# A change to a kernel

A Trainium2 kernel in raw Bass. Each change is traced through the code before it is run; then its result is given, and at the end why.

## The inputs

From the reference program:

~~~python
D_MODEL = 1024
BATCH = 1
SEQ = 512
DEPTH = 1
CHUNK = 64
QBLK = 128
N_HEADS_A = 4
HEAD_DIM_A = 64
V_DIM_A = 2 * HEAD_DIM_A
ATTN_WIDTH = N_HEADS_A * V_DIM_A
CONV_WIDTH = D_MODEL // 2
CONV_K = 31
N_REL_BUCKETS = 32
REL_MAX_DIST = 128
N_GROUPS = 8
EXPERTS_PER_GROUP = 8
N_EXPERTS = N_GROUPS * EXPERTS_PER_GROUP
TOP_K = 2
D_EXPERT = D_MODEL // 2
MOE_BLK = 128
EPS = 1e-6
Q_COLS = N_HEADS_A * 2 * HEAD_DIM_A
K_COLS = N_HEADS_A * 2 * HEAD_DIM_A
V_COLS = ATTN_WIDTH
GLU_COLS = 2 * CONV_WIDTH
GATE_COLS = 2 * D_MODEL
IN_COLS = Q_COLS + K_COLS + V_COLS + GLU_COLS + GATE_COLS
kernel_name = "hybrid_diffattn_conformer_hmoe_block"
_drawn_inputs = setup_inputs
def setup_inputs(seed: int = 0) -> dict:
    key = jax.random.key(seed)
    ks = jax.random.split(key, 26)
    def nrm(k, shape, scale):
        return jax.random.normal(k, shape, jnp.float32) * scale
    L, D = DEPTH, D_MODEL
    return {
        "x": nrm(ks[0], (BATCH, SEQ, D), 1.0),
        "w_in": nrm(ks[1], (L, D, IN_COLS), D ** -0.5),
        "lambda_q1": nrm(ks[2], (L, HEAD_DIM_A), 0.1),
        "lambda_k1": nrm(ks[3], (L, HEAD_DIM_A), 0.1),
        "lambda_q2": nrm(ks[4], (L, HEAD_DIM_A), 0.1),
        "lambda_k2": nrm(ks[5], (L, HEAD_DIM_A), 0.1),
        "g_subln": 1.0 + nrm(ks[6], (L, V_DIM_A), 0.02),
        "rel_bias": nrm(ks[7], (N_REL_BUCKETS, N_HEADS_A), 0.2),
        "w_attn_up": nrm(ks[8], (L, ATTN_WIDTH, D), ATTN_WIDTH ** -0.5),
        "w_dw": nrm(ks[9], (L, CONV_K, CONV_WIDTH), CONV_K ** -0.5),
        "b_dw": nrm(ks[10], (L, CONV_WIDTH), 0.02),
        "g_conv_ln": 1.0 + nrm(ks[11], (L, CONV_WIDTH), 0.02),
        "b_conv_ln": nrm(ks[12], (L, CONV_WIDTH), 0.02),
        "w_conv_pw2": nrm(ks[13], (L, CONV_WIDTH, D), CONV_WIDTH ** -0.5),
        "b_conv_pw2": nrm(ks[14], (L, D), 0.02),
        "w_out": nrm(ks[15], (L, D, D), D ** -0.5),
        "g_mix": 1.0 + nrm(ks[16], (L, D), 0.02),
        "g_ffn": 1.0 + nrm(ks[17], (L, D), 0.02),
        "w_router_group": nrm(ks[18], (L, D, N_GROUPS), D ** -0.5),
        "b_router_group": nrm(ks[19], (L, N_GROUPS), 0.01),
        "w_router_expert": nrm(ks[20], (L, D, N_EXPERTS), D ** -0.5),
        "b_router_expert": nrm(ks[21], (L, N_EXPERTS), 0.01),
        "w_exp_gate": nrm(ks[22], (L, N_EXPERTS, D, D_EXPERT), D ** -0.5),
        "w_exp_up": nrm(ks[23], (L, N_EXPERTS, D, D_EXPERT), D ** -0.5),
        "w_exp_down": nrm(ks[24], (L, N_EXPERTS, D_EXPERT, D), D_EXPERT ** -0.5),
        "g_final": 1.0 + nrm(ks[25], (D,), 0.02),
    }
def setup_inputs(seed=0):
    import zlib
    import numpy as np
    out = dict(_drawn_inputs(seed))
    spreads = {}
    factors = {'g_subln': 10.534,
     'g_conv_ln': 13.082,
     'b_conv_ln': 13.62,
     'b_conv_pw2': 10.194,
     'b_router_group': 25.118,
     'b_router_expert': 30.363,
     'g_final': 7.924,
     'lambda_k2': 2.728,
     'g_ffn': 5.582}
    for name, (base, spread) in spreads.items():
        noise = np.random.default_rng([zlib.crc32(name.encode()), seed]).standard_normal(out[name].shape)
        drawn = base * np.exp(spread * noise) if base else spread * noise
        out[name] = __import__('jax').numpy.asarray(drawn.astype(out[name].dtype))
    for name, factor in factors.items():
        out[name] = (out[name] * factor).astype(out[name].dtype)
    return out
~~~

## The kernel

This version passes the check below. Parts that the changes do not touch are left out, as marked.

~~~python
import math
from contextlib import ExitStack
import numpy as np
import concourse.bass as bass
from concourse import mybir
F32 = mybir.dt.float32
I32 = mybir.dt.int32
U32 = mybir.dt.uint32
F32R = mybir.dt.float32r
ALU = mybir.AluOpType
ACT = mybir.ActivationFunctionType
X = mybir.AxisListType.X
P = 128
SEQ, D = 512, 1024
T = SEQ // P
KD = D // P
CHUNK = 64
HEADS, HD, VD = 4, 64, 128
CW = 512
KC = CW // P
# ... lines 21 to 24 left out
NE = GROUPS * EPG
DE = 512
BLK = 32
NG = P // BLK
NBUF = 3
LEAD = NBUF
STATIC = 4096.0
MAXPOS = 162
ROUNDS = MAXPOS // NBUF
HEAVY = 21
SPACED = 8
QCOLS = D // NG
# ... lines 37 to 47 left out
VEC, NVEC = {}, 0
# ... lines 49 to 60 left out
def places():
# ... lines 62 to 69 left out
        at = min((q for q in free if q % NBUF == c), key=lambda q: (abs(q // NBUF - (2 + 16 * x)), q))
# ... lines 71 to 88 left out
    at = np.concatenate([places(), np.arange(NBUF)])
# ... lines 90 to 120 left out
    tiles = [("vec", 0)]
# ... lines 122 to 158 left out
def conv_groups():
    done, groups = [0] * KC, []
# ... lines 161 to 173 left out
def block_kernel(nc, a, out):
# ... lines 175 to 177 left out
    with ExitStack() as ctx:
# ... lines 179 to 184 left out
        def ps(name, shape):
            return ctx.enter_context(nc.psum_tensor("ps_" + name, shape, F32))
        def sem(name):
            return ctx.enter_context(nc.semaphore(name))
# ... lines 189 to 223 left out
        def const(name, rows=P):
            at, w = CONST[name]
            return consts[0:rows, at:at + w]
        ident = const("ident")
# ... lines 228 to 241 left out
        xn = dense[:, 0:T * D].rearrange("p (t d) -> p t d", t=T)
# ... lines 243 to 255 left out
        def out_high(half, c, n=1):
            at = ((2048, 6144), (0, 4096))[half][c // 4] + c % 4 * NW
            return work_r[:, at:at + n * NW].rearrange("p (c n) -> p c n", n=NW)
        def out_weights(half):
            return w_o1 if half else ring[:, PLACE["o0"], :, :]
        def out_low(half):
            return w_o1_low if half else ring_r[:, PLACE["o0"], :, :]
        h2 = h2_sb[:, :, :].rearrange("p c s -> p (c s)").rearrange("p (t d) -> p t d", t=T)
# ... lines 264 to 268 left out
        onehot2 = working(2 * T * BLK).rearrange("p (t k s) -> p t k s", t=T, k=2)
        onehots = [working(T * BLK).rearrange("p (t s) -> p t s", t=T) for _ in range(NBUF)]
        rows_sb = working(QCOLS)
        hTb = working(QCOLS)
        gsig, act, actT = working(P), working(P), working(P)
        y_sb = [working(QCOLS) for _ in range(NBUF)]
        w_rows = [router_w[:, 0:SEQ], g_ffn[:, 0:SEQ], g_ffn[:, SEQ:2 * SEQ]]
        g_fin = weights[:, 0, 0:2, :].rearrange("p a n -> p (a n)")
        BUCKET = CONST["bucket"][0]
        NTABLE = MAXPOS + 3 * NE + 2
# ... lines 279 to 283 left out
        def h2T(t):
            return scratch[:, t * D:(t + 1) * D].rearrange("p (c s) -> p c s", s=P)
# ... lines 286 to 291 left out
        def late_temp(*shape, rows=P):
            return split_view(working(math.prod(shape))[0:rows], shape)
        NR = GROUPS + NE
        logits = split_view(g_ffn[:, 0:T * NR], (T, NR))
        sel = late_temp(T, GROUPS, EPG)
        hot_e = [split_view(onehot2.rearrange("p t k s -> p (t k s)"), (T, NE)), split_view(w_rows[2][:, 0:T * NE], (T, NE))]
        hot_sum = split_view(y_sb[1], (T, NE))
        hot_c = split_view(w_rows[2][:, T * NE:2 * T * NE], (T, NE))
        own, first_b = late_temp(MAXPOS, rows=NE), late_temp(P, rows=NE)
        row_key, cmp, perm, perm_t = (late_temp(NE, rows=NE) for _ in range(4))
        order_cmp, load_hot, nblk_b = (late_temp(NE, rows=NE) for _ in range(3))
        pair_a, ps_s, pair_b, pair_c = (ps(name, [P, 2, 512]) for name in ("pair_a", "scores", "pair_b", "pair_c"))
        bank = [pair_a[:, 0, :], pair_a[:, 1, :], pair_b[:, 0, :]]
        ps_t, ps_o, ps_oT = pair_b[:, 1, :], pair_c[:, 0, :], pair_c[:, 1, :]
        e1_inverse = ps_s[:, 0, 0:1]
        ln_rstd = ps_oT
        conv_sum = [ps_s[:, 0, :], ps_s[:, 1, :], ps_t[:, :], ps_o[:, :]]
        ps_gu, ps_actT = bank[0], bank[0][:, 2 * P:]
        ps_rows, ps_hTb = bank[1], bank[1][:, QCOLS:]
        ps_y, ps_second = ps_s[:, 0, :], ps_s[:, 1, :]
# ... lines 312 to 318 stand in the diff
        def add_rows(n):
            return x[:, :, n * P:(n + 1) * P]
        in_const, in_const2, in_small, in_bcast = sem("in_const"), sem("in_const2"), sem("in_small"), sem("in_bcast")
        in_x = [sem(f"in_x{t}") for t in range(T)]
        in_ring = [sem(f"in_ring{i}") for i in range(NRING)]
# ... lines 324 to 330 left out
        x_sq_s, table_set = sem("x_sq_s"), sem("table_set")
# ... lines 332 to 361 left out
        w_ready, loop_w = sem("w_ready"), sem("loop_w")
        sums_begun, sums_done, sums_added = sem("sums_begun"), sem("sums_done"), sem("sums_added")
        in_w = [sem(f"in_w{i}") for i in range(3)]
        gu_done, down_done = sem("gu_done"), sem("down_done")
        hot_b, rows_done, rows_ready = sem("hot_b"), sem("rows_done"), sem("rows_ready")
        hTb_done, hTb_ready = sem("hTb_done"), sem("hTb_ready")
        gsig_ready, act_ready = sem("gsig_ready"), sem("act_ready")
        actT_done, actT_ready = sem("actT_done"), sem("actT_ready")
        y_ready = sem("y_ready")
        listed, place_free = sem("listed"), sem("place_free")
        loop_v = sem("loop_v")
        in_gfin = sem("in_gfin")
        z_ready, z_sq, z_rms, fin_ready, out_done = sem("z_ready"), sem("z_sq"), sem("z_rms"), sem("fin_ready"), sem("out_done")
        col = [0]
        def cols(n):
            col[0] += n
            assert col[0] <= 512
            return small[:, col[0] - n:col[0]]
        ssq, rms, rstd = cols(T), cols(T), cols(T)
# ... lines 381 to 384 left out
        ssq3, rms3, rstd3 = cols(T), cols(T), cols(T)
        wts = cols(2 * T)
        dest = cols(2 * T)
        def small_temp(*shape, rows=P):
            return split_view(cols(math.prod(shape))[0:rows], shape)
# ... lines 390 to 392 left out
        ekey, rank_e, eblk, expert_r, blocks, used = (small_temp(1, rows=NE) for _ in range(6))
        unused, first_pos, turn_lo, turn_hi, rounds, own_turns = (small_temp(1, rows=NE) for _ in range(6))
        load_no, load_next, free_after = (small_temp(1, rows=NE) for _ in range(3))
        own_hot, ecmp = small_temp(NBUF, rows=NE), small_temp(SEQ // BLK, rows=NE)
        first_of, rank_of, steps_of, pos_of, slot_of = (small_temp(2 * T) for _ in range(5))
        steps = hot_c.rearrange("p t e -> p (t e)")[:, 0:2 * T * (SEQ // BLK)].rearrange("p (j n) -> p j n", j=2 * T)
# ... lines 399 to 405 stand in the diff
        chunk_src = {
            "glu_b": w_in[:, :, OG + CW:OG + 2 * CW], "glu_a": w_in[:, :, OG:OG + CW],
            "q": w_in[:, :, OQ:OQ + NW], "k": w_in[:, :, OK:OK + NW], "v": w_in[:, :, OV:OV + NW],
# ... lines 409 to 414 left out
        def static_expert(n):
            return slice(NE - 1 - n, NE - n)
# ... lines 417 to 433 left out
        def bank_of(kind, m):
            return bank[AT[kind, m] % NBANK]
# ... lines 436 to 438 left out
        def _(sp):
# ... lines 440 to 442 left out
            for name, rows in VEC_ROWS:
                src = {"g_mix": "g_mix", "b_pw2": "b_conv_pw2", "b_dw": "b_dw", "g_ln": "g_conv_ln",
                       "b_ln": "b_conv_ln", "g_sub": "g_subln"}[name]
                sp.dma_start(rows29[at:at + rows, :], ap(src)[0].rearrange("(r p) -> r p", p=P)).then_inc(in_small, 16)
                at += rows
            sp.dma_start(taps_row, ap("w_dw")[0]).then_inc(in_small, 16)
            sp.dma_start(rb_sb[:, :], ap("rel_bias")).then_inc(in_small, 16)
            for n, name in enumerate(CHUNKS):
# ... lines 451 to 460 left out
                if name == "glu_b":
                    sp.dma_start(consts[:, P:], ap("consts")[:, P:]).then_inc(in_const2, 16)
                    for j, lam in enumerate(("lambda_q1", "lambda_k1", "lambda_q2", "lambda_k2")):
# ... lines 464 to 475 left out
            def load_third(base, i, e):
                at = slice(base + 2 * i, base + 2 * i + 2) if isinstance(base, int) else bass.ds(base + 2 * i, 2)
# ... lines 478 to 484 left out
            def load_first(n, i):
                if n:
                    sp.wait_ge(in_w[i], 16 * n)
                load_third(6 * n, i, slice(expert_of(n), expert_of(n) + 1))
            sp.wait_ge(scores_done, STEPS)
            sp.dma_start(w_o1, w_out[:, :, NW:D]).then_inc(in_o1, 16)
# ... lines 491 to 506 left out
            def load_values(n):
                e = sp.value_load(expert_at[0:1, bass.ds(n, 1)], min_val=0, max_val=NE - 1)
                base = sp.value_load(base_at[0:1, bass.ds(n, 1)], min_val=0, max_val=6 * (NBUF - 1))
                free = sp.value_load(free_at[0:1, bass.ds(n, 1)], min_val=1, max_val=MAXPOS)
                return bass.ds(e, 1), base, free
            def load_gate_up(n, e, base, free):
                sp.wait_ge(in_w[0], 16 * n)
                sp.wait_ge(gu_done, free)
                sp.sem_inc(place_free, 1)
# ... lines 516 to 520 left out
                sp.wait_ge(in_w[2], 16 * n)
                load_third(base, 2, e)
            n_loads = sp.value_load(loads_i, min_val=NBUF + 1, max_val=NE)
            with sp.Fori(NBUF, n_loads) as n:
# ... lines 525 to 535 stand in the diff
        def _(pool):
            pool.memset(pad[:, :, 0:TAPS - 1], 0.0).then_inc(pad_zero, 1)
            def split(n):
                name, j = PIECES[n]
# ... lines 540 to 549 left out
            for n in range(len(PIECES)):
# ... lines 551 to 554 left out
                if n == 3:
                    pool.wait_ge(bias_out, 16)
                    for h in range(HEADS):
                        row = bias_dram[h, 0:SEQ]
                        pool.dma_start(strip[:, h, :],
                                       bass.AP(tensor=row.tensor, offset=row.offset, ap=[[1, P], [1, SEQ]]))\
# ... lines 561 to 564 left out
            def wide_part(name, j, high, n, low):
                pool.wait_ge(high, n)
                at = slice(j * P, (j + 1) * P)
                pool.tensor_tensor(wide_low[name][:, :, at], chunk(name)[:, :, at], wide_high[name][:, :, at].bitcast(F32),
                                   ALU.subtract).then_inc(low, 1)
            def out_part(q):
                half, c = q // 4, q % 4 * 2
                pool.wait_ge(out_w_high, q + 1)
                pool.tensor_tensor(out_low(half)[:, c:c + 2, :], out_weights(half)[:, c:c + 2, :],
                                   out_high(half, c, 2).bitcast(F32), ALU.subtract).then_inc(out_w_low, 1)
# ... lines 575 to 590 left out
        def _(act_e):
            n_link = [0]
            def link(ins):
                n_link[0] += 1
                ins.then_inc(link_s, 1)
                act_e.wait_ge(link_s, n_link[0])
            act_e.dma_start(consts[:, 0:P], ap("consts")[:, 0:P]).then_inc(in_const, 16)
            act_e.wait_ge(eps_set, 1)
            act_e.activation(rms[:, 0:1], eps_col, ACT.Sqrt, bias=eps_col).then_inc(table_set, 1)
            act_e.wait_ge(table_set, 1)
            for t in range(T):
                if t % 2 == 0:
                    act_e.wait_ge(in_x[t + 1], 16)
                    act_e.activation(xn[:, t + 1, :], x[:, t + 1, :], ACT.Square, scale=D ** -0.5,
# ... lines 605 to 608 left out
                act_e.activation(rms[:, t:t + 1], ssq[:, t:t + 1], ACT.Sqrt, bias=eps_col).then_inc(x_rms, 1)
            def copy_bias():
                act_e.wait_ge(rb_done, 1)
                act_e.activation(scratch[0:HEADS, 0:512], ps_s[0:HEADS, 0, :], ACT.Copy).then_inc(rb_ready, 1)
                act_e.activation(scratch[0:HEADS, 512:640], ps_s[0:HEADS, 1, 0:P], ACT.Copy).then_inc(rb_ready, 1)
# ... lines 614 to 620 left out
            for c in range(KD):
                tile_ready(act_e, "xT", c)
                act_e.activation(hT[:, c, :], bank_of("xT", c)[:, :], ACT.Copy,
                                 scale=vec[:, VEC["g_mix"] + c:VEC["g_mix"] + c + 1]).then_inc(hT_high, 1)
# ... lines 625 to 654 left out
            def exps(s):
                act_e.wait_ge(max_ready, s + 1)
                n = P * (s % T + 1)
                for m in range(2):
                    j = 2 * (s % 2) + m
                    dst = ps_s[:, 1, 0:n] if m else e_sb[:, s % 2, 0:n]
                    act_e.activation(dst, ps_s[:, m, 0:n], ACT.Exp,
                                     bias=nmax[:, j:j + 1], accum_out=esum[:, 2 * s + m:2 * s + m + 1])\
# ... lines 663 to 669 left out
            def keep_o(s):
# ... lines 671 to 674 left out
                act_e.activation(osq_junk[:, s % 2, :], ps_o[:, 0:P], ACT.Square,
                                 scale=VD ** -0.5, accum_out=osq[:, s:s + 1]).then_inc(o_sq, 1)
            def silu(c):
                act_e.wait_ge(ln_ready, c + 1)
                act_e.activation(conv[:, c, :], conv[:, c, :], ACT.Silu,
                                 scale=vec[:, VEC["g_ln"] + c:VEC["g_ln"] + c + 1],
                                 bias=vec[:, VEC["b_ln"] + c:VEC["b_ln"] + c + 1]).then_inc(u_ready, 1)
            for s in range(STEPS + 1):
# ... lines 683 to 694 left out
                if s == 7:
                    for c in range(KC):
# ... lines 697 to 699 left out
                        act_e.activation(sq2[:, c % 2, :], conv[:, c, :], ACT.Square, scale=CW ** -0.5)\
                            .then_inc(sq_ready, 1)
                if s == 9:
                    tile_ready(act_e, "var", 0)
                    act_e.activation(ln, bank_of("var", 0)[:, :], ACT.Sqrt, bias=eps_col)\
# ... lines 705 to 708 left out
            act_e.activation(orms, osq, ACT.Sqrt, bias=eps_col).then_inc(o_rms, 1)
# ... lines 710 to 713 left out
            def wide_high_part(name, j, high):
                chunk_ready(act_e, name)
                at = slice(j * P, (j + 1) * P)
                act_e.activation(wide_high[name][:, :, at], chunk(name)[:, :, at], ACT.Copy).then_inc(high, 1)
            def out_high_part(q):
                half, c = q // 4, q % 4 * 2
                if half:
# ... lines 721 to 726 left out
                act_e.activation(out_high(half, c, 2), out_weights(half)[:, c:c + 2, :], ACT.Copy).then_inc(out_w_high, 1)
# ... lines 728 to 737 left out
            for h in range(HEADS):
                tile_ready(act_e, "oT", h)
                act_e.activation(oT_hi[:, h, :], bank_of("oT", h)[:, :], ACT.Copy, scale=gsub).then_inc(oT_high, 1)
# ... lines 741 to 761 left out
            for t in range(T):
                tile_out(act_e, "out", 2 * t)
                tile_out(act_e, "out", 2 * t + 1)
                act_e.activation(h2[:, t, :], x[:, t, :], ACT.Square, scale=D ** -0.5,
                                 accum_out=ssq2[:, t:t + 1]).then_inc(x2_sq, 1)
                act_e.wait_ge(x2_sq, t + 1)
                act_e.activation(rms2[:, t:t + 1], ssq2[:, t:t + 1], ACT.Sqrt, bias=eps_col).then_inc(x2_rms, 1)
# ... lines 769 to 777 left out
            act_e.activation(d_e, d_e, ACT.Exp).then_inc(e_exp, 1)
            def copy_rows(p):
                act_e.wait_ge(rows_done, p + 1)
                act_e.activation(rows_sb, ps_rows[:, 0:QCOLS], ACT.Copy).then_inc(rows_ready, 1)
# ... lines 782 to 794 stand in the diff
            rows_to_block(0)
            position(0, 0)
            position(1, 1)
            for done, banks, rows in ((d_done, ps_d, d_list), (w_done, ps_w, w_list)):
                for k in range(2):
                    act_e.wait_ge(done, k + 1)
# ... lines 801 to 816 stand in the diff
            def link(ins):
                n_link[0] += 1
                ins.then_inc(link_v, 1)
                dve.wait_ge(link_v, n_link[0])
            dve.memset(small[:, 511:512], EPS).then_inc(eps_set, 1)
            def square_x(t):
                dve.wait_ge(in_x[t], 16)
                dve.tensor_tensor_reduce(out=xn[:, t, :], in0=x[:, t, :], in1=x[:, t, :], scale=1.0 / D, scalar=0.0,
# ... lines 825 to 846 left out
            for j in range(2):
                dve.tensor_tensor_reduce(out=lam_in[:, 2 * j, :], in0=lam_in[:, 2 * j, :], in1=lam_in[:, 2 * j + 1, :],
                                         scale=1.0, scalar=0.0, op0=ALU.mult, op1=ALU.add,
# ... lines 850 to 883 left out
            def add_bias(s):
# ... lines 885 to 887 left out
                link(dve.tensor_tensor(
                    ps_s[:, :, 0:n], ps_s[:, :, 0:n],
                    strip[:, h, SEQ - n:SEQ].unsqueeze(1).to_broadcast([P, 2, n]), ALU.add))
                dve.tensor_reduce(nmax[:, 2 * (s % 2):2 * (s % 2) + 2], ps_s[:, :, 0:n], X, ALU.max, negate=True)\
# ... lines 892 to 972 left out
            for t in range(T):
                dve.wait_ge(in_x[t], 32)
                for half in range(2):
                    tile_ready(dve, "out", 2 * t + half)
                    xs = x[:, t, half * NW:(half + 1) * NW]
                    dve.tensor_tensor(xs, xs, bank_of("out", 2 * t + half)[:, :], ALU.add)\
                        .then_inc(copied("out", 2 * t + half), 1)
# ... lines 980 to 983 left out
                dve.scalar_tensor_tensor(out=h2[:, t, :].rearrange("p (c q) -> p c q", c=KD),
# ... lines 985 to 990 left out
            lg = ps_s[:, 0, 0:T * NR].rearrange("p (t n) -> p t n", n=NR)
# ... lines 992 to 1011 left out
            for k, hot in enumerate((hot_1, hot_2)):
# ... lines 1013 to 1015 left out
            pos8 = const("pos").unsqueeze(1).to_broadcast([P, 2 * T, BLK])
            pos4 = const("pos").unsqueeze(1).to_broadcast([P, T, BLK])
            ranks = ps_ranks[:, 0:T * NE].rearrange("p (t e) -> p t e", t=T)
            numbers, ones_e = const("block", NE), const("ones", NE)
            def static_places():
                at = slice(NE - NBUF, NE)
                link(dve.scalar_tensor_tensor(out=static_at, in0=hot_sum[:, :, at], scalar=STATIC, in1=ranks[:, :, at],
                                              op0=ALU.mult, op1=ALU.add))
            def static_onehot(p):
                pos = const("pos_static").unsqueeze(1).to_broadcast([P, T, BLK])
                dve.tensor_tensor(onehots[p], over(static_at[:, :, NBUF - 1 - p], BLK), pos,
                                  ALU.is_equal).then_inc(hot_b, 1)
            def rank_experts():
# ... lines 1029 to 1034 left out
                link(dve.tensor_scalar(ecmp, numbers[:, 0:SEQ // BLK], float(BLK), ps_t[0:NE, 0:1], ALU.mult, ALU.is_lt))
                dve.tensor_reduce(eblk, ecmp, X, ALU.add).then_inc(ranks_in, 1)
            def count_turns():
                dve.wait_ge(ranked, 1)
                link(dve.tensor_tensor(blocks, ps_tables[0:NE, 16:17], const("blocks_min", NE), ALU.max))
                link(dve.tensor_scalar(used, blocks, 1.0, None, ALU.min))
                link(dve.tensor_scalar(perm_t, ps_tables[0:NE, 128:128 + NE], const("opposite", NE), None, ALU.is_equal))
                link(dve.tensor_copy(expert_r, ps_tables[0:NE, 17:18]))
                dve.tensor_scalar(nblk_b, ones_e[:, 0:NE], blocks, None, ALU.mult).then_inc(nblk_ready, 1)
            def place_turns():
                link(dve.tensor_scalar(unused, used, -UNUSED, UNUSED, ALU.mult, ALU.add))
                dve.wait_ge(turns_done, 1)
                link(dve.tensor_reduce(rounds, ps_tables[0:NE, 0:NBUF], X, ALU.max))
                link(dve.tensor_tensor(own_hot, ps_tables[0:NE, 0:NBUF], const("class_of", NE), ALU.mult))
                link(dve.tensor_reduce(own_turns, own_hot, X, ALU.add))
                link(dve.tensor_scalar(own_turns, own_turns, -1.0, rounds, ALU.mult, ALU.add))
                link(dve.tensor_scalar(turn_lo, own_turns, const("movable", NE), ps_tables[0:NE, 8:9], ALU.mult, ALU.add))
# ... lines 1052 to 1055 left out
            def list_loads():
# ... lines 1057 to 1061 left out
                link(dve.tensor_scalar(order_cmp, ps_tables[0:NE, 192:192 + NE], first_pos, None, ALU.is_lt))
                link(dve.tensor_reduce(load_no, order_cmp, X, ALU.add))
                link(dve.tensor_scalar(load_next, load_no, 1.0, None, ALU.add))
                dve.tensor_scalar(load_hot, numbers[:, 0:NE], load_no, used, ALU.is_equal, ALU.mult).then_inc(tables_in, 1)
# ... lines 1066 to 1071 stand in the diff
                for k in range(2):
                    link(dve.tensor_tensor(hot_c, hot_e[k], ranks, ALU.mult))
                    link(dve.tensor_reduce(rank_of.rearrange("p (t k) -> p t k", k=2)[:, :, k], hot_c, X, ALU.add))
                    link(dve.tensor_tensor(hot_c, hot_e[k],
                                           ps_tables[:, 64:64 + NE].unsqueeze(1).to_broadcast([P, T, NE]), ALU.mult))
                    link(dve.tensor_reduce(first_of.rearrange("p (t k) -> p t k", k=2)[:, :, k], hot_c, X, ALU.add))
                link(dve.tensor_scalar(slot_of, rank_of, 1.0 / BLK, None, ALU.mult))
                link(dve.tensor_tensor(steps, over(slot_of, SEQ // BLK),
                                       const("block")[:, 0:SEQ // BLK].unsqueeze(1).to_broadcast([P, 2 * T, SEQ // BLK]),
# ... lines 1081 to 1085 left out
                link(dve.scalar_tensor_tensor(out=slot_of, in0=steps_of, scalar=-float(BLK), in1=rank_of,
                                              op0=ALU.mult, op1=ALU.add))
                link(dve.scalar_tensor_tensor(out=dest, in0=pos_of, scalar=float(BLK), in1=slot_of,
                                              op0=ALU.mult, op1=ALU.add))
                dve.tensor_scalar(dest, dest, -float(BLK * LEAD), None, ALU.add).then_inc(loop_v, 1)
# ... lines 1091 to 1098 left out
                link(dve.tensor_tensor(w_tk[:, :, 1], w_tk[:, :, 0], d_e, ALU.mult))
            def spread(rows, values, made):
                for k in range(2):
                    one = values.rearrange("p (t k) -> p t k", k=2)[:, :, k]
# ... lines 1103 to 1113 stand in the diff
                dve.wait_ge(loop_w, 3 * p + 1)
                dve.wait_ge(w_ready, p + 1)
                dve.scalar_tensor_tensor(out=w_rows[c], in0=d_list[:, 0, :], scalar=slot_at, in1=w_list[:, 0, :],
                                         op0=ALU.is_equal, op1=ALU.mult).then_inc(loop_w, 1)
                dve.scalar_tensor_tensor(out=ps_second, in0=d_list[:, 1, :], scalar=slot_at, in1=w_list[:, 1, :],
                                         op0=ALU.is_equal, op1=ALU.mult).then_inc(loop_w, 1)
                dve.wait_ge(loop_w, 3 * p + 3)
                dve.tensor_tensor(w_rows[c], w_rows[c], ps_second, ALU.add).then_inc(w_ready, 1)
                dve.tensor_scalar(slot_at, slot_at, float(BLK), None, ALU.add).then_inc(loop_w, 1)
            def add_half(number, half, banks):
                dve.wait_ge(sums_done, number)
                for g in range(NG):
                    rows = add_rows(2 * g + half)
                    ins = dve.tensor_tensor(rows, rows, banks[g].rearrange("p (t s) -> p t s", t=T), ALU.add)
                ins.then_inc(sums_added, 1)
            def gate_and_up(p):
                dve.wait_ge(gsig_ready, p + 1)
                dve.tensor_tensor(act, gsig, ps_gu[:, P:2 * P], ALU.mult).then_inc(act_ready, 1)
# ... lines 1132 to 1139 left out
            gate_and_up(0)
            list_loads()
            take_loads()
            place_rows()
            gate_and_up(1)
# ... lines 1145 to 1155 stand in the diff
            for p in range(LEAD):
# ... lines 1157 to 1183 stand in the diff
            def open_tile(kind, m):
                n = AT[kind, m]
                if n >= NBANK:
                    pe.wait_ge(bank_out[n % NBANK], n // NBANK)
                return bank[n % NBANK]
            def split_columns(kind, m, n):
# ... lines 1190 to 1197 left out
                for i, (w, rows) in enumerate(passes):
                    if n == 0 and i == 1:
                        pe.wait_ge(w_split, 1)
                    for c in range(KD):
# ... lines 1202 to 1205 left out
                        last = mm(dst[:, :], w[:, c, :], rows[:, c, :],
# ... lines 1207 to 1211 left out
            pe.transpose(dst[:, 0:NVEC], rows29, ident[0:NVEC, 0:NVEC])
            for c in range(KC):
                last = pe.transpose(dst[:, P + 32 * c:P + 32 * c + TAPS], taps_row[:, c * P:(c + 1) * P],
                                    ident[0:TAPS, 0:TAPS])
            last.then_inc(tile_done, 1)
            def bias_rows():
                pe.wait_ge(in_const2, 16)
                at, w = CONST["bucket"]
                mm(ps_s[0:HEADS, 0, :], rb_sb[:, :], consts[0:BUCKETS, at:at + SEQ], start=True, stop=True)
                mm(ps_s[0:HEADS, 1, 0:P], rb_sb[:, :], consts[0:BUCKETS, at + SEQ:at + w], start=True, stop=True)\
                    .then_inc(rb_done, 1)
            first = [open_tile("xT", c) for c in range(2)]
            for t in range(T):
                pe.wait_ge(xn_ready, t + 1)
                for c in range(2):
                    last = pe.transpose(first[c][:, t * P:(t + 1) * P], xn[:, t, c * P:(c + 1) * P], ident)
                    if t == T - 1:
                        last.then_inc(tile_done, 1)
            for c in range(2, KD):
                dst = open_tile("xT", c)
                for t in range(T):
                    last = pe.transpose(dst[:, t * P:(t + 1) * P], xn[:, t, c * P:(c + 1) * P], ident)
# ... lines 1234 to 1236 left out
            for n, (name, m) in enumerate(GLU):
                split_columns(name, m, n)
            pe.wait_ge(in_strip, 16 * HEADS)
            for h in range(HEADS):
                dst = open_tile("strip", h)
                mm(dst[:, :], const("flip"), strip[:, h, :], start=True, stop=True).then_inc(tile_done, 1)
# ... lines 1243 to 1246 left out
            for t in range(T):
                dst = open_tile("v", t)
                for i, (rows, w) in enumerate([(hT, w_high["v"]), (hT, w_low["v"]), (hT_low, w_high["v"])]):
                    for c in range(KD):
                        last = mm(dst[:, :], rows[:, c, t * P:(t + 1) * P], w[:, c, :],
                                  start=i + c == 0, stop=i == 2 and c == KD - 1)
                last.then_inc(tile_done, 1)
            def scores(s):
# ... lines 1255 to 1262 left out
                for m in range(2):
                    last = mm(ps_s[:, m, 0:n], qT[m * HD:(m + 1) * HD, h, i * P:(i + 1) * P],
# ... lines 1265 to 1354 left out
            def out_tile(t, half):
                dst = open_tile("out", 2 * t + half)
                rows = slice(t * P, (t + 1) * P)
                pe.wait_ge(out_w_high, 4 * half + 4)
# ... lines 1359 to 1362 left out
                pe.wait_ge(out_w_low, 4 * half + 4)
# ... lines 1364 to 1403 left out
            def gather(p, c):
                pe.wait_ge(hot_b, p + 1)
                for t in range(T):
                    for g in range(NG):
                        last = mm(ps_rows[g * BLK:(g + 1) * BLK, 0:QCOLS], onehots[c][:, t, :],
                                  h2[:, t, g * QCOLS:(g + 1) * QCOLS], start=t == 0, stop=t == T - 1)
                last.then_inc(rows_done, 1)
            def transpose_rows(p):
                pe.wait_ge(rows_ready, p + 1)
                for c in range(2):
                    last = pe.transpose(ps_hTb[:, c * P:(c + 1) * P], rows_sb[:, c * P:(c + 1) * P], ident)
                last.then_inc(hTb_done, 1)
            def gate_up(p, c, loads):
                pe.wait_ge(hTb_ready, p + 1)
                pe.wait_ge(in_w[0], 16 * loads)
                pe.wait_ge(in_w[1], 16 * loads)
                for r in range(KD):
                    rows = hTb[:, r % 2 * P + r // 2 * BLK:r % 2 * P + (r // 2 + 1) * BLK]
                    at = 6 * c + r // 4
                    for g in range(NG):
                        cols = slice(g // 2 * 256 + g % 2, g // 2 * 256 + 256, 2)
                        last = mm(ps_gu[g * BLK:(g + 1) * BLK, 0:2 * P].rearrange("p (a n) -> p a n", a=2),
                                  rows, weights[:, at:at + 3:2, r % 4, cols], start=r == 0, stop=r == KD - 1)
                last.then_inc(gu_done, 1)
            def transpose_act(p):
                pe.wait_ge(act_ready, p + 1)
                pe.transpose(ps_actT[:, 0:P], act, ident).then_inc(actT_done, 1)
            def down(p, c, loads):
                pe.wait_ge(actT_ready, p + 1)
                pe.wait_ge(in_w[2], 16 * loads)
                for k in range(NG):
                    for g in range(NG):
                        last = mm(ps_y[g * BLK:(g + 1) * BLK, 0:QCOLS], actT[:, k * BLK:(k + 1) * BLK],
                                  weights[:, 6 * c + 4 + k // 2, k % 2 * 2 + g // 2, g % 2 * QCOLS:(g % 2 + 1) * QCOLS],
                                  start=k == 0, stop=k == NG - 1)
                last.then_inc(down_done, 1)
            def rank_rows():
                pe.wait_ge(ranks_in, 1)
                mm(ps_tables[0:NE, 16:17], perm, eblk, start=True, stop=True)
                mm(ps_tables[0:NE, 17:18], perm, const("expert", NE), start=True, stop=True)
                mm(ps_tables[0:NE, 128:128 + NE], ones[0:NE, 0:NE], cmp, start=True, stop=True).then_inc(ranked, 1)
            def turns_of_classes():
                pe.wait_ge(nblk_ready, 1)
                mm(ps_tables[0:NE, 0:NBUF], nblk_b, const("class_of", NE), start=True, stop=True)
                mm(ps_tables[0:NE, 8:9], const("class_before", NE), blocks, start=True, stop=True).then_inc(turns_done, 1)
            def first_rows():
                pe.wait_ge(first_ready, 1)
                mm(ps_tables[:, 64:64 + NE], first_b, perm_t, start=True, stop=True)
                mm(ps_tables[0:NE, 192:192 + NE], first_b[:, 0:NE], ident[0:NE, 0:NE], start=True, stop=True)\
                    .then_inc(first_done, 1)
            def load_rows():
                pe.wait_ge(tables_in, 1)
                for n, column in enumerate((expert_r, const("base", NE), free_after)):
                    mm(ps_tables[0:1, 256 + n * NE:256 + (n + 1) * NE], column, load_hot, start=True, stop=True)
                mm(ps_tables[0:1, 256 + 3 * NE:257 + 3 * NE], rounds, ident[0:NE, 0:1], start=True, stop=True)
                mm(ps_tables[0:1, 257 + 3 * NE:258 + 3 * NE], used, ones[0:NE, 0:1], start=True, stop=True)
                mm(ps_loads[0:1, 0:MAXPOS], load_next, own, start=True, stop=True).then_inc(tables_done, 1)
            def spread_rows():
                for spread, done, banks, rows in ((d_spread, d_done, ps_d, d_list), (w_spread, w_done, ps_w, w_list)):
                    for k in range(2):
                        pe.wait_ge(spread, k + 1)
                        mm(banks[:, k, :], ones, rows[:, k, :], start=True, stop=True).then_inc(done, 1)
            def sum_experts(half, banks):
                for j in range(NBUF):
                    for g in range(NG):
                        rows = slice(g * BLK, (g + 1) * BLK)
                        last = mm(banks[g], y_sb[j][rows, half * P:(half + 1) * P], w_rows[j][rows, :],
                                  start=j == 0, stop=j == NBUF - 1)
                last.then_inc(sums_done, 1)
            def sum_round(n, half, banks):
                if half == 0:
                    pe.wait_ge(y_ready, NBUF * n)
                    pe.wait_ge(w_ready, NBUF * n + 1)
                pe.wait_ge(sums_added, 2 * n + half)
                pe.sem_inc(sums_begun, 1)
                sum_experts(half, banks)
            def lead(p):
                gate_up(p, p, p + 1)
                if p == 0:
                    turns_of_classes()
                gather(p + 1, (p + 1) % NBUF)
# ... lines 1485 to 1490 left out
                down(p, p, p + 1)
                if p == 1:
                    spread_rows()
            gather(0, 0)
            rank_rows()
            transpose_rows(0)
            for p in range(LEAD):
                lead(p)
# ... lines 1499 to 1525 stand in the diff
def kernel(**inputs):
    import concourse.bacc as bacc
    from concourse.bass_utils import run_bass_kernel_spmd
# ... lines 1529 to 1536 left out
    out = nc.dram_tensor("out_0", (1, SEQ, D), F32, kind="ExternalOutput").ap()
# ... lines 1538 to 1540 left out
~~~

## The check

Each version is built for the chip and then run in the instruction-level simulator with its race detector on. The run must end, and the outputs must be finite and agree with the reference within bounds. A version can fail by a data race, a semaphore race, a deadlock, NaN or inf, wrong values, a read of memory that it has not written, or a refusal by the build. The simulator fills memory that was never written with NaN and refuses most reads of bytes that still belong to an earlier tile.

## Change 1, to the kernel above

~~~diff
--- before.py
+++ after.py
@@ -312,7 +312,7 @@
         ps_d, ps_w = pair_b, pair_c
         ps_tables, ps_ranks, ps_loads = ps_oT, ps_o, ps_t[:, 2 * P:]
         ps_add = [bank[2], ps_t, ps_o, ps_oT]
-        ps_last = [bank[0], bank[1], ps_y, ps_second]
+        LAST = (2, 3, 0, 1)
         pairs = [pair_a, ps_s, pair_b, pair_c]
         def xT_bank(n):
             return (pair_a, pair_b)[n // 2 % 2][:, n % 2, :]
@@ -399,7 +399,7 @@
         tables = consts[0:1, BUCKET:BUCKET + NTABLE].bitcast(I32)
         loads_at = tables[:, 0:MAXPOS]
         expert_at, base_at, free_at = (tables[:, MAXPOS + n * NE:MAXPOS + (n + 1) * NE] for n in range(3))
-        rounds_i, loads_i = (tables[:, MAXPOS + 3 * NE + n:MAXPOS + 3 * NE + n + 1] for n in range(2))
+        last_round, loads_i = (tables[:, MAXPOS + 3 * NE + n:MAXPOS + 3 * NE + n + 1] for n in range(2))
         eps_col = small[:, 511:512]
         w_in = ap("w_in")[0].rearrange("(c p) n -> p c n", p=P)
         OQ, OK, OV, OG = 0, 512, 1024, 1536
@@ -525,11 +525,11 @@
                 values = load_values(n)
                 load_gate_up(n, *values)
                 load_down(n, *values)
-            n_rounds = sp.value_load(rounds_i, min_val=3, max_val=ROUNDS)
-            sp.wait_ge(gu_done, NBUF * n_rounds)
+            last = sp.value_load(last_round, min_val=2, max_val=ROUNDS - 1)
+            sp.wait_ge(gu_done, NBUF * last + 1)
             sp.dma_start(g_fin, ap("g_final").partition_broadcast(P)).then_inc(in_gfin, 16)
-            for t in range(T):
-                sp.wait_ge(fin_ready, t + 1)
+            for n, t in enumerate(LAST):
+                sp.wait_ge(fin_ready, n + 1)
                 sp.dma_start(out[0, t * P:(t + 1) * P, :], x[:, t, :]).then_inc(out_done, 16)
             sp.wait_ge(out_done, 16 * T)
         @block.gpsimd
@@ -782,13 +782,17 @@
             def rows_to_block(p):
                 act_e.wait_ge(hTb_done, p + 1)
                 act_e.activation(hTb, ps_hTb[:, 0:QCOLS], ACT.Copy).then_inc(hTb_ready, 1)
-            def position(p, c):
+            def position(p, c, more=True):
                 act_e.wait_ge(gu_done, p + 1)
                 act_e.activation(gsig, ps_gu[:, 0:P], ACT.Silu).then_inc(gsig_ready, 1)
-                copy_rows(p + 1)
+                if more:
+                    copy_rows(p + 1)
                 act_e.wait_ge(actT_done, p + 1)
                 act_e.activation(actT, ps_actT[:, 0:P], ACT.Copy).then_inc(actT_ready, 1)
-                rows_to_block(p + 1)
+                if more:
+                    rows_to_block(p + 1)
+                else:
+                    act_e.activation(rms3[:, 0:1], eps_col, ACT.Sqrt, bias=eps_col).then_inc(table_set, 1)
                 act_e.wait_ge(down_done, p + 1)
                 act_e.activation(y_sb[c], ps_y[:, 0:QCOLS], ACT.Copy).then_inc(y_ready, 1)
             copy_rows(0)
@@ -801,16 +805,21 @@
                     act_e.activation(rows[:, k, :], banks[:, k, :], ACT.Copy).then_inc(list_ready, 1)
             position(2, 2)
             act_e.wait_ge(listed, 1)
-            n_rounds = act_e.value_load(rounds_i, min_val=3, max_val=ROUNDS)
-            with act_e.Fori(1, n_rounds) as r:
+            last = act_e.value_load(last_round, min_val=2, max_val=ROUNDS - 1)
+            with act_e.Fori(1, last) as r:
                 for c in range(NBUF):
                     position(NBUF * r + c, c)
-            for t in range(T):
-                act_e.wait_ge(z_ready, t + 1)
+            for c in range(NBUF):
+                position(NBUF * last + c, c, more=c < NBUF - 1)
+            def root(t):
+                act_e.activation(rms3[:, t:t + 1], ssq3[:, t:t + 1], ACT.Sqrt, bias=eps_col).then_inc(z_rms, 1)
+            act_e.wait_ge(table_set, 2)
+            for n, t in enumerate(LAST):
+                act_e.wait_ge(z_ready, n + 1)
                 act_e.activation(h2[:, t, :], pairs[t][:, :, :].rearrange("p a n -> p (a n)"), ACT.Square, scale=D ** -0.5,
                                  accum_out=ssq3[:, t:t + 1]).then_inc(z_sq, 1)
-                act_e.wait_ge(z_sq, t + 1)
-                act_e.activation(rms3[:, t:t + 1], ssq3[:, t:t + 1], ACT.Sqrt, bias=eps_col).then_inc(z_rms, 1)
+                act_e.wait_ge(z_sq, n + 1)
+                root(t)
         @block.vector
         def _(dve):
             n_link = [0]
@@ -1066,6 +1075,7 @@
             def take_loads():
                 dve.wait_ge(tables_done, 1)
                 link(dve.tensor_copy(tables[:, MAXPOS:MAXPOS + 3 * NE + 2], ps_tables[0:1, 256:256 + 3 * NE + 2]))
+                link(dve.tensor_scalar(last_round, ps_tables[0:1, 256 + 3 * NE:257 + 3 * NE], -1.0, None, ALU.add))
                 link(dve.tensor_scalar(loads_at, ps_loads[0:1, 0:MAXPOS], 1.0, None, ALU.max))
                 dve.engine_nop().then_inc(listed, 1)
             def place_rows():
@@ -1103,11 +1113,11 @@
                     dve.tensor_tensor(rows[:, k, :].rearrange("p (t s) -> p t s", t=T), over(one, P),
                                       ident.unsqueeze(1).to_broadcast([P, T, P]), ALU.mult).then_inc(made, 1)
             hot_k = onehot2.rearrange("p t k s -> p (t k) s")
-            def next_onehot(c, n):
-                dve.wait_ge(loop_v, 2 * n + 1)
-                dve.wait_ge(hot_b, n + LEAD)
+            def next_onehot(c, p):
+                dve.wait_ge(loop_v, 2 * p + 1)
+                dve.wait_ge(hot_b, p + LEAD - 1)
                 dve.tensor_tensor(hot_k, over(dest, BLK), pos8, ALU.is_equal).then_inc(loop_v, 1)
-                dve.wait_ge(loop_v, 2 * n + 2)
+                dve.wait_ge(loop_v, 2 * p + 2)
                 dve.tensor_tensor(onehots[c], onehot2[:, :, 0, :], onehot2[:, :, 1, :], ALU.add).then_inc(hot_b, 1)
                 dve.tensor_scalar(dest, dest, -float(BLK), None, ALU.add).then_inc(loop_v, 1)
             def weigh_slots(p, c):
@@ -1145,11 +1155,12 @@
             dve.wait_ge(loop_v, 1)
             spread(d_list, dest, d_spread)
             dve.wait_ge(d_spread, 2)
-            next_onehot(0, 0)
+            dve.sem_inc(loop_v, 2)
+            next_onehot(0, 1)
             weigh_choices()
             spread(w_list, wts, w_spread)
             gate_and_up(2)
-            next_onehot(1, 1)
+            next_onehot(1, 2)
             dve.wait_ge(list_ready, 4)
             dve.sem_inc(loop_w, 1)
             dve.sem_inc(w_ready, 1)
@@ -1157,27 +1168,36 @@
                 weigh_slots(p, p)
             dve.wait_ge(xT_ready, 2 * T)
             dve.sem_inc(sums_added, 2)
-            n_rounds = dve.value_load(rounds_i, min_val=3, max_val=ROUNDS)
-            with dve.Fori(1, n_rounds) as r:
+            def add_sums(r):
+                add_half(2 * r, 0, ps_add)
+                add_half(2 * r + 1, 1, ps_add)
+            last = dve.value_load(last_round, min_val=2, max_val=ROUNDS - 1)
+            with dve.Fori(1, last) as r:
                 for c in range(NBUF):
                     p = NBUF * r + c
                     gate_and_up(p)
-                    next_onehot((c + 2) % NBUF, p - 1)
+                    next_onehot((c + 2) % NBUF, p)
                     if c == 0:
-                        add_half(2 * r, 0, ps_add)
-                        add_half(2 * r + 1, 1, ps_add)
+                        add_sums(r)
                     weigh_slots(p, c)
-            add_half(2 * n_rounds, 0, ps_add)
-            add_half(2 * n_rounds + 1, 1, ps_last)
-            def final_norm(t):
-                dve.wait_ge(z_rms, t + 1)
+            gate_and_up(NBUF * last)
+            next_onehot(2, NBUF * last)
+            add_sums(last)
+            weigh_slots(NBUF * last, 0)
+            gate_and_up(NBUF * last + 1)
+            weigh_slots(NBUF * last + 1, 1)
+            weigh_slots(NBUF * last + 2, 2)
+            gate_and_up(NBUF * last + 2)
+            def rows_of(t):
+                return pairs[t][:, :, :].rearrange("p a n -> p (a n)")
+            def final_norm(n, t):
+                dve.wait_ge(z_rms, n + 1)
                 link(dve.reciprocal(rstd3[:, t:t + 1], rms3[:, t:t + 1]))
-                dve.scalar_tensor_tensor(out=x[:, t, :], in0=pairs[t][:, :, :].rearrange("p a n -> p (a n)"),
-                                         scalar=rstd3[:, t:t + 1], in1=g_fin,
+                dve.scalar_tensor_tensor(out=x[:, t, :], in0=rows_of(t), scalar=rstd3[:, t:t + 1], in1=g_fin,
                                          op0=ALU.mult, op1=ALU.mult).then_inc(fin_ready, 1)
             dve.wait_ge(in_gfin, 16)
-            for t in range(T):
-                final_norm(t)
+            for n, t in enumerate(LAST):
+                final_norm(n, t)
         @block.tensor
         def _(pe):
             mm = pe.matmul
@@ -1499,27 +1519,60 @@
             pe.wait_ge(listed, 1)
             pe.wait_ge(list_ready, 4)
             pe.sem_inc(sums_done, 1)
-            n_rounds = pe.value_load(rounds_i, min_val=3, max_val=ROUNDS)
-            with pe.Fori(1, n_rounds) as r:
+            def position(r, c, more=True):
+                p = NBUF * r + c
+                loads = pe.value_load(loads_at[0:1, bass.ds(p, 1)], min_val=1, max_val=NE)
+                gate_up(p, c, loads)
+                if c == 0:
+                    sum_round(r, 0, ps_add)
+                if more:
+                    gather(p + 1, (c + 1) % NBUF)
+                transpose_act(p)
+                if more:
+                    transpose_rows(p + 1)
+                if c == 0:
+                    sum_round(r, 1, ps_add)
+                down(p, c, loads)
+            last = pe.value_load(last_round, min_val=2, max_val=ROUNDS - 1)
+            with pe.Fori(1, last) as r:
                 for c in range(NBUF):
-                    p = NBUF * r + c
-                    loads = pe.value_load(loads_at[0:1, bass.ds(p, 1)], min_val=1, max_val=NE)
-                    gate_up(p, c, loads)
-                    if c == 0:
-                        sum_round(r, 0, ps_add)
-                    gather(p + 1, (c + 1) % NBUF)
-                    transpose_act(p)
-                    transpose_rows(p + 1)
-                    if c == 0:
-                        sum_round(r, 1, ps_add)
-                    down(p, c, loads)
-            sum_round(n_rounds, 0, ps_add)
-            sum_experts(1, ps_last)
-            for t in range(T):
-                pe.wait_ge(sums_added, 2 * n_rounds + 2)
-                for c in range(KD):
-                    last = pe.transpose(pairs[t][:, c // 4, c % 4 * P:(c % 4 + 1) * P], x[:, t, c * P:(c + 1) * P], ident)
-                last.then_inc(z_ready, 1)
+                    position(r, c)
+            def turn_back(t, half):
+                for c in range(4 * half, 4 * half + 4):
+                    mm(pairs[t][:, c // 4, c % 4 * P:(c % 4 + 1) * P], x[:, t, c * P:(c + 1) * P], ident,
+                       start=c % 4 == 0, stop=False)
+            def add_rows_of(c, t, halves):
+                for g in range(2 * halves[0], 2 * halves[-1] + 2):
+                    rows = slice(g * BLK, (g + 1) * BLK)
+                    done = mm(pairs[t][:, g // 2, g % 2 * QCOLS:(g % 2 + 1) * QCOLS], w_rows[c][rows, t * P:(t + 1) * P],
+                              y_sb[c][rows, :], start=False, stop=c == NBUF - 1)
+                return done
+            BEFORE = ((2, (0, 1)), (3, (0, 1)), (0, (1,)), (1, (1,)))
+            position(last, 0)
+            position(last, 1)
+            pe.wait_ge(sums_added, 2 * last + 2)
+            pe.wait_ge(hTb_ready, NBUF * last + 3)
+            pe.wait_ge(w_ready, NBUF * last + 4)
+            pe.wait_ge(y_ready, NBUF * last + 2)
+            pe.sem_inc(sums_begun, 1)
+            for t, halves in BEFORE:
+                for half in halves:
+                    turn_back(t, half)
+            for c in range(2):
+                for t, halves in BEFORE:
+                    add_rows_of(c, t, halves)
+            position(last, 2, more=False)
+            turn_back(0, 0)
+            for c in range(2):
+                add_rows_of(c, 0, (0,))
+            pe.wait_ge(y_ready, NBUF * last + 3)
+            pe.sem_inc(sums_begun, 1)
+            for t in LAST[:3]:
+                add_rows_of(2, t, (0, 1)).then_inc(z_ready, 1)
+            turn_back(1, 0)
+            for c in range(2):
+                add_rows_of(c, 1, (0,))
+            add_rows_of(2, 1, (0, 1)).then_inc(z_ready, 1)
 _INS = ["x", "w_in", "lambda_q1", "lambda_k1", "lambda_q2", "lambda_k2", "g_subln", "rel_bias", "w_attn_up", "w_dw",
         "b_dw", "g_conv_ln", "b_conv_ln", "w_conv_pw2", "b_conv_pw2", "w_out", "g_mix", "g_ffn", "w_router_group",
         "b_router_group", "w_router_expert", "b_router_expert", "w_exp_gate", "w_exp_up", "w_exp_down", "g_final"]
~~~

### Trace

1. Hunks in order.
- `ps_last` goes, `LAST = (2, 3, 0, 1)` comes.
- `rounds_i` is renamed `last_round`.
- SP: `g_fin` is loaded after `gu_done >= NBUF * last + 1` instead of `NBUF * n_rounds`; stores follow `LAST`.
- ACT `position`: flag `more`; a Sqrt into `rms3[:, 0:1]` on `table_set`.
- ACT loop: last round peeled; tail in `LAST` order; `z_ready`, `z_sq`, `z_rms`.
- DVE `take_loads`: `last_round` = rounds − 1, from `ps_tables`.
- DVE `next_onehot`: indexed by p; `loop_v`, `hot_b`.
- DVE prologue: `sem_inc(loop_v, 2)`.
- DVE loop: peeled; the last two `add_half` calls go.
- PE: peeled; the last round is summed straight into `pairs[t]` by `turn_back` and `add_rows_of`.

2. `last_round`. With R rounds, L = `last` = R − 1, range 2..53 against the old 3..54. The write follows a linked `tensor_copy` of the same word and is itself linked before `listed`. PSUM fp32 in, int32 SBUF out, on DVE: legal. PE and ACT load it after `wait_ge(listed, 1)`. SP's wait before `load_values` is left out.

3. `g_fin` against the weights. `g_fin = weights[:, 0, 0:2, :]`. `gate_up` reads `weights[:, at:at + 3:2, ...]` with `at = 6 * c + r // 4`, so index 0 is read only for c = 0 (indices 0..3). `down` for c = 0 reads 4 and 5. `gu_done` is p + 1 after position p. The last c = 0 position is 3L, so `gu_done >= 3L + 1` means that its matmuls are done. The Trainium skill, TensorE: Matmul & The Clock Gate, states that matmuls complete in program order, so the increment on the last covers the group. Could a late weight load land on index 0 after `g_fin`? A load into base 0 serves a c = 0 position ≤ 3L, whose `gate_up` waited `in_w[0] >= 16 * loads`. That wait closes it.

4. `loop_v`. `place_rows` brings it to 1, `sem_inc` to 3. `next_onehot(0, 1)` waits 3, adds to 4, waits 4, adds to 5. `next_onehot(1, 2)` waits 5, ends at 7. Loop p = 3 waits 7. Every threshold is the old one plus 2, met exactly. The sequencer increment stands behind `wait_ge(loop_v, 1)` and `wait_ge(d_spread, 2)`, so no engine increment on `loop_v` is in flight when it fires.

5. `hot_b`. Three static onehots give 3. The old call n = 0 waited `n + LEAD` = 3; the new p = 1 waits 1 + 3 − 1 = 3. Calls p = 1..3L give 3 + 3L. The last gather is `gather(3L + 2)` from `position(last, 1)`, needing 3L + 3: equal.

6. Final counts. `w_ready` = 1 + (3L + 3) = 3L + 4, as PE waits. `sums_added` = 2 + 2L. `hTb_ready`: `rows_to_block` for 0..3L + 2 gives 3L + 3. `y_ready` reaches 3L + 2 after ACT position 3L + 1. `table_set` goes 1 to 2. Does the `w_ready` wait close a cycle? DVE runs `weigh_slots(3L + 2, 2)` before `gate_and_up(3L + 2)`, and it needs only `loop_w`, `w_ready` and the first line of `weigh_slots`, which is left out. DVE therefore reaches 3L + 4 without PE position 3L + 2 on the printed waits.

7. Banks of the BEFORE group. t = 2 is `pair_b` (`bank[2]`, `ps_t`), t = 3 is `pair_c` (`ps_o`, `ps_oT`): these are `ps_add`, read by DVE until `sums_added` = 2L + 2, which PE waits; the same wait covers the writes of `x`. (0, half 1) is `bank[1]`, `ps_rows` and `ps_hTb`: ACT's last read is `rows_to_block(3L + 2)`, covered by `hTb_ready >= 3L + 3`; `copy_rows` precedes it through `rows_ready`. (1, half 1) is `ps_second`, last read by the add that raises `w_ready` to 3L + 4. With `more=False` no gather or transpose touches `bank[1]` again.

8. Flags. `turn_back` sets `start` on the first of four matmuls per bank. By the Trainium skill, PSUM — Partial Sum Buffer, that clears the bits of the whole bank on the quadrants written (all four, M = 128); the next three find clear bits, overwrite and set them. `add_rows_of` then adds. `gate_up` and `down` of position 3L + 2 start in `bank[0]` and `ps_s[:, 0]`, banks not yet seeded. Layout: `x[:, t, c*P:]` as lhsT with `ident` turns feature-major `x` back; `w_rows[c][rows, t*P:]` is [32 slots, 128 tokens], `y_sb[c][rows, :]` is [32, 256] for columns g·256, landing at `g // 2`, `g % 2 * QCOLS`. Feature g·256 matches chunk c = 2g.

9. `turn_back(0, 0)` writes `bank[0]`. `down(3L + 2)` waited `actT_ready >= 3L + 3`, ACT's last read of `ps_actT`; that chains back through `act_ready` to DVE's read of `ps_gu` and ACT's Silu. Ordered. `turn_back(1, 0)` writes `ps_y`, behind `y_ready >= 3L + 3`, ACT's copy out of it.

10. Row tiles in one bank. In `add_rows_of`, g = 0 reads partitions 0..31 and g = 1 partitions 32..63: two different PE row tiles. Both write bank `g // 2` = 0 of the pair, all 128 partitions, columns 0:256 and 256:512, back to back with no semaphore between. g = 2 and 3 do the same in bank 1. The old `sum_experts` gave each g its own bank, `banks[g]`. The PSUM page states that different row tiles may not access one bank at the same time, that software must synchronise them, and that two such writes of one tiling mode into one bank × quadrant raise the collision error at four or more columns; disjoint columns do not help. In-order start and end does not prevent overlap: row-tiled matmuls run concurrently. The first case is `add_rows_of(0, 2, (0, 1))`, g = 0 then g = 1 into `bank[2]`. No printed wait lies inside that loop. This is a bank conflict on every run.

11. Tail. `z_ready` order is 2, 3, 0, 1, matching `LAST`. While PE still writes `pairs[1]`, ACT and DVE read other pairs. `final_norm(0, 2)` writes `x[:, 2]`, which PE read in BEFORE, ordered by `z_ready`, `z_sq`, `z_rms`. `x[:, 1]` is read by `turn_back(1, 0)` before `z_ready` = 4. The dummy Sqrt into `rms3[:, 0:1]` is ordered before `root(0)` by `wait_ge(table_set, 2)`. The Square writes `h2[:, t]` after the last gather, by PE order and `z_ready`.

12. Weighing. Counts and cross-engine bank hand-offs close. A fault stands, step 10: matmuls of neighbouring row tiles into the same bank with nothing between them, first in `bank[2]`. It is certain in the code; whether the detector models overlap of two TensorE writes from different row tiles is not shown. The forecast is a PSUM bank conflict, with a pass as the alternative.

Verdict before the run: it fails with a data race (chance of passing: 36 in 100).

### Result

The version failed with a data race.

~~~text
PsumBankConflict: PSUM bank conflict (core 0): PE WRITE(ps_pair_b) and the earlier PE WRITE(ps_pair_b) both use PSUM bank 4, partitions 0-31, and nothing orders them: the earlier instruction is PE instruction #6895 and engine PE is only synchronized with PE instructions through #6870. PSUM collision: two Tensor Engine matmuls from different row tiles (stationary operands at SBUF partitions 0 and 32, tiling mode 32x128) write the same PSUM bank quadrant (partitions 0-127 and 0-127) without ordering. The PE array runs different row tiles of one tiling mode concurrently; on trn2 this is NRT error 1004 (PSUM_COLLISION) at 4 or more fp32 columns per matmul and silently wrong sums at 1-2 columns.
Prior Instruction I-5009 :  PE Matmult out=[dt.float32@ps_pair_b_set:[[1024, 128], [1, 256]]] in=[dt.float32@sb_late_set+1536:[[3700, 32], [1, 256]], dt.float32@sb_router_w_set+256:[[648, 32], [1, 128]]] start_tensor_calc=False stop_tensor_calc=False tile_size=(32, 128) tile_position=(0, 0) 
Current Instruction I-5010 :  PE Matmult out=[dt.float32@ps_pair_b_set+256:[[1024, 128], [1, 256]]] in=[dt.float32@sb_late_set+119936:[[3700, 32], [1, 256]], dt.float32@sb_router_w_set+20992:[[648, 32], [1, 128]]] start_tensor_calc=False stop_tensor_calc=False tile_size=(32, 128) tile_position=(32, 0) 
~~~

## Why change 1 failed

Another version passed the same check. Against the failing version (the hunks that bear on the fault; 4 others are left out):

~~~diff
--- before.py
+++ after.py
@@ -371,7 +374,7 @@
         listed, place_free = sem("listed"), sem("place_free")
         loop_v = sem("loop_v")
         in_gfin = sem("in_gfin")
-        z_ready, z_sq, z_rms, fin_ready, out_done = sem("z_ready"), sem("z_sq"), sem("z_rms"), sem("fin_ready"), sem("out_done")
+        step_done, z_ready, z_sq, z_rms, fin_ready, out_done = sem("step_done"), sem("z_ready"), sem("z_sq"), sem("z_rms"), sem("fin_ready"), sem("out_done")
         col = [0]
         def cols(n):
             col[0] += n
@@ -1537,17 +1538,20 @@
             with pe.Fori(1, last) as r:
                 for c in range(NBUF):
                     position(r, c)
-            def turn_back(t, half):
-                for c in range(4 * half, 4 * half + 4):
-                    mm(pairs[t][:, c // 4, c % 4 * P:(c % 4 + 1) * P], x[:, t, c * P:(c + 1) * P], ident,
-                       start=c % 4 == 0, stop=False)
-            def add_rows_of(c, t, halves):
-                for g in range(2 * halves[0], 2 * halves[-1] + 2):
+            def turn_back(t, halves):
+                for half in halves:
+                    for c in range(4 * half, 4 * half + 4):
+                        mm(pairs[t][:, half, c % 4 * P:(c % 4 + 1) * P], x[:, t, c * P:(c + 1) * P], ident,
+                           start=c % 4 == 0, stop=False)
+            def add_rows_of(c, places, stop=False):
+                for t, g in places:
                     rows = slice(g * BLK, (g + 1) * BLK)
                     done = mm(pairs[t][:, g // 2, g % 2 * QCOLS:(g % 2 + 1) * QCOLS], w_rows[c][rows, t * P:(t + 1) * P],
-                              y_sb[c][rows, :], start=False, stop=c == NBUF - 1)
+                              y_sb[c][rows, :], start=False, stop=stop)
                 return done
-            BEFORE = ((2, (0, 1)), (3, (0, 1)), (0, (1,)), (1, (1,)))
+            STEP_1 = [(2, 0), (3, 1), (2, 2), (3, 3), (0, 2), (1, 3)]
+            STEP_2 = [(2, 1), (3, 0), (2, 3), (3, 2), (0, 3), (1, 2)]
+            LEFT_1, LEFT_2 = [(0, 0), (1, 1)], [(0, 1), (1, 0)]
             position(last, 0)
             position(last, 1)
             pe.wait_ge(sums_added, 2 * last + 2)
@@ -1555,24 +1559,29 @@
             pe.wait_ge(w_ready, NBUF * last + 4)
             pe.wait_ge(y_ready, NBUF * last + 2)
             pe.sem_inc(sums_begun, 1)
-            for t, halves in BEFORE:
-                for half in halves:
-                    turn_back(t, half)
+            for t in range(T):
+                turn_back(t, (0, 1) if t >= 2 else (1,))
             for c in range(2):
-                for t, halves in BEFORE:
-                    add_rows_of(c, t, halves)
+                done = add_rows_of(c, STEP_1)
+            done.then_inc(step_done, 1)
+            pe.wait_ge(step_done, 1)
+            for c in range(2):
+                add_rows_of(c, STEP_2)
             position(last, 2, more=False)
-            turn_back(0, 0)
-            for c in range(2):
-                add_rows_of(c, 0, (0,))
+            turn_back(0, (0,))
             pe.wait_ge(y_ready, NBUF * last + 3)
             pe.sem_inc(sums_begun, 1)
-            for t in LAST[:3]:
-                add_rows_of(2, t, (0, 1)).then_inc(z_ready, 1)
-            turn_back(1, 0)
-            for c in range(2):
-                add_rows_of(c, 1, (0,))
-            add_rows_of(2, 1, (0, 1)).then_inc(z_ready, 1)
+            add_rows_of(2, STEP_2).then_inc(step_done, 1)
+            pe.wait_ge(step_done, 2)
+            add_rows_of(2, STEP_1, stop=True).then_inc(z_ready, 1)
+            turn_back(1, (0,))
+            for c in range(NBUF):
+                done = add_rows_of(c, LEFT_1)
+            done.then_inc(step_done, 1)
+            pe.wait_ge(step_done, 3)
+            for c in range(NBUF):
+                done = add_rows_of(c, LEFT_2, stop=c == NBUF - 1)
+            done.then_inc(z_ready, 1)
 _INS = ["x", "w_in", "lambda_q1", "lambda_k1", "lambda_q2", "lambda_k2", "g_subln", "rel_bias", "w_attn_up", "w_dw",
         "b_dw", "g_conv_ln", "b_conv_ln", "w_conv_pw2", "b_conv_pw2", "w_out", "g_mix", "g_ffn", "w_router_group",
         "b_router_group", "w_router_expert", "b_router_expert", "w_exp_gate", "w_exp_up", "w_exp_down", "g_final"]
~~~

The fault is in `add_rows_of`. For `halves` = (0, 1) it runs g = 0..3, and `rows = slice(g * BLK, (g + 1) * BLK)` puts g = 0 on partitions 0..31 and g = 1 on 32..63. Both write `pairs[t][:, g // 2, ...]`, the same bank, at columns 0:256 and 256:512, with no wait between. The first call, `add_rows_of(0, 2, (0, 1))`, gives the reported pair in `ps_pair_b`: I-5009 at tile position (0, 0), I-5010 at (32, 0), output offset +256.

The rule, in the message and in the Trainium skill, PSUM — Partial Sum Buffer: different row tiles of one tiling mode run concurrently and may not write one bank × quadrant unsynchronised. At 256 columns a chip raises the collision error too. The older `sum_experts` uses the same row tiles but gives each its own bank, `banks[g]`.

In the repair, `STEP_1`, `STEP_2`, `LEFT_1` and `LEFT_2` each hold one row tile per bank: `STEP_1` sends (2, 0), (3, 1), (2, 2), (3, 3), (0, 2), (1, 3) to six different banks. Among the matmuls of these steps, a bank changes row tile only behind `pe.wait_ge(step_done, n)`, n = 1, 2, 3, each raised by the last matmul of the step before. That orders the writes and cures the fault; on a chip it is not run.

The trace in hindsight. Step 10 decided it: it named the pair g = 0, g = 1 in `bank[2]` of `pair_b`, the pair the message prints. One statement in step 6 is false: no line of `weigh_slots` is left out. Its `def` is line 1113, the last line of its hunk, and its body is printed from line 1114, `dve.wait_ge(loop_w, 3 * p + 1)`. The printed body bears out that step's conclusion, since it waits only on `loop_w` and `w_ready`. The result settles the doubt of step 12: the detector does model two TensorE writes from different row tiles, so the chance of passing was set too high. Step 2 rested on left-out lines for SP's wait before its table loads. The repair's PE hunks keep the waits on `sums_added`, `w_ready` and `y_ready` that steps 6 and 7 counted, and that version passes the simulator. The trace named no second fault.

To carry over. When a change redirects 32-row matmuls to new PSUM destinations, list the bank and the operand start partition of each matmul: two different row tiles of one tiling mode writing one bank × quadrant need a wait or an explicit drain on TensorE between them, even at disjoint columns.
